# A change to a kernel

A Trainium2 kernel in raw Bass. Each change is traced through the code before it is run; then its result is given, and at the end why.

## The inputs

From the reference program:

~~~python
D_MODEL = 1024
BATCH = 1
SEQ = 128
DEPTH = 1
DEC_BATCH = 1
DEC_SEQ = 512
PAST_LEN = 128
F32 = jnp.float32
GRID_W = 64
EPS = 1e-6
FNET_W = 256
FNET_GROUPS = 4
LRU_W = 256
LRU_BLOCKS = 4
LRU_CONV = 4
LRU_C = 8.0
SC_W = 256
SC_CONV = 3
MLA_HEADS = 8
Q_LORA = 384
KV_LORA = 256
NOPE = 64
ROPE = 32
V_DIM = 64
QK_DIM = NOPE + ROPE
MLA_OUT = MLA_HEADS * V_DIM
N_FREQ = ROPE // 4
ROPE_BASE = 10000.0
ATTN_SCALE = QK_DIM ** -0.5
Q_BLOCK = 128
N_BRANCH = 4
IN_WIDTHS = (FNET_W, LRU_W, LRU_W, SC_W, SC_W, SC_W, Q_LORA, KV_LORA, ROPE)
D_IN = FNET_W + 2 * LRU_W + 3 * SC_W + Q_LORA + KV_LORA + ROPE
N_GROUPS = 4
EXP_PER_GROUP = 8
N_EXPERTS = N_GROUPS * EXP_PER_GROUP
TOP_K = 2
D_EXPERT = 256
kernel_name = 'hybrid_diffusion_prefix_trunk_step'
~~~

The reference program's inputs, by name, type and shape:

~~~text
x_prompt: float32 [1, 128, 1024]
x_sample: float32 [1, 512, 1024]
cache_ckv: float32 [1, 1, 128, 256]
cache_krope: float32 [1, 1, 128, 32]
state_rglru: float32 [1, 1, 2, 256]
c: float32 [1, 1024]
c_ctx: float32 [1024]
norm1_g: float32 [1, 1024]
norm2_g: float32 [1, 1024]
w_ada: float32 [1, 1024, 6144]
b_ada: float32 [1, 6144]
w_in: float32 [1, 1024, 2208]
lru_conv: float32 [1, 4, 256]
lru_wa: float32 [1, 2, 4, 64, 64]
lru_ba: float32 [1, 2, 256]
lru_wx: float32 [1, 2, 4, 64, 64]
lru_bx: float32 [1, 2, 256]
lru_lam: float32 [1, 2, 256]
sc_conv: float32 [1, 3, 256]
g_qa: float32 [1, 384]
w_qb: float32 [1, 384, 8, 96]
g_kva: float32 [1, 256]
w_kvb: float32 [1, 256, 8, 128]
g_qn: float32 [1, 96]
g_kn: float32 [1, 96]
w_pf: float32 [1, 256, 1024]
w_pl: float32 [1, 256, 1024]
w_ps: float32 [1, 256, 1024]
w_pm: float32 [1, 512, 1024]
w_gate: float32 [1, 1024, 4096]
w_out: float32 [1, 1024, 1024]
w_gr: float32 [1, 1024, 4]
b_gr: float32 [1, 4]
w_er: float32 [1, 1024, 32]
b_er: float32 [1, 32]
w1: float32 [1, 32, 1024, 256]
w3: float32 [1, 32, 1024, 256]
w2: float32 [1, 32, 256, 1024]
~~~

## The kernel

This version passes the check below. Parts that the changes do not touch are left out, as marked.

~~~python
from contextlib import ExitStack
import numpy as np
import concourse.bass as bass
from concourse import mybir
P = 128
D = 1024
KD = D // P
NLAT = 512
NCTX = 128
NT = NLAT + NCTX
TT = NT // P
LT = NLAT // P
PAST = 128
KEYS = NT + PAST
KT = KEYS // P
H = 8
NOPE, ROPE, VD = 64, 32, 64
QK = NOPE + ROPE
# ... lines 19 to 23 left out
ATTN_SCALE = float(QK) ** -0.5
# ... lines 25 to 39 left out
XLAT, XCTX = 2, 2 + NLAT + 3
XW = XCTX + NCTX + 1
SLAT, SCTX = 1, 1 + NLAT + 2
SW = SCTX + NCTX + 1
RING = 4096
# ... lines 45 to 50 left out
AX = mybir.AxisListType
def columns(parts):
    at, where = 0, {}
    for name, width in parts:
        where[name] = (at, at + width)
        at += width
    return where, at
COLS, NCOLS = columns([("b_ada", ADA), ("g1", KD), ("g2", KD), ("conv", 8), ("sc", 6), ("ba", 4), ("bx", 4),
                       ("lam", 4), ("g_qa", 3), ("g_kva", 2), ("h0", 4), ("gq", 1), ("gk", 1)])
CONST, NCONST = columns([("ident", P), ("tri", P), ("cos", LT * HALF), ("sin", LT * HALF), ("rev4", NG),
                         ("rev8", NE8), ("ebase", NE), ("xio", NX), ("tok", TT), ("cs64", 2 * P),
                         ("dftc", 2 * P)])
# ... lines 63 to 69 stand in the diff
FRONT += [(n, 1) for n in ("xl0", "xl1", "c0", "c1", "ar4", "xs0", "xs1", "gl0", "gl1", "ar5", "l00r", "l00i", "b0",
                           "l01r", "l01i", "b1", "l10r", "l10i", "uf0", "l11r", "l11i", "uf1", "ar6",
                           "fa0", "fa1", "fa2", "fa3", "fa4", "fy0", "fy1", "ar7",
# ... lines 73 to 77 left out
JOB = {n: i for i, (n, _) in enumerate(FRONT)}
def filled_count(name):
    return JOB[name] + 1
def drained_count(n):
    return sum(d for i, (_, d) in enumerate(FRONT[:n + 1]) if i % 4 == n % 4)
LAST_IN_SLOT = [drained_count(max(i for i in range(len(FRONT)) if i % 4 == s)) for s in range(4)]
RING_USES = [f"ada{i}" for i in range(4)]
RING_USES += ["win0", "ada4", "win1", "ada5", "win2", "ada6", "dft", "ada7", "qkvA", "qkvB"]
RING_USES += [f"ada{i}" for i in range(8, ADA_CHUNKS)] + ["wkv", "wq"]
# ... lines 87 to 93 stand in the diff
def build(nc, a, out):
    ctx = ExitStack()
    with ctx:
        def sb(name, n, dt=F32):
            return ctx.enter_context(nc.sbuf_tensor(name, [P, n], dt))
        def sem(name):
            return ctx.enter_context(nc.semaphore(name))
        def view(t, at, *shape):
            v = t[:, at:at + int(np.prod(shape))]
            if len(shape) == 1:
                return v
            names = "abcd"[:len(shape)]
            return v.rearrange(f"p ({' '.join(names)}) -> p {' '.join(names)}",
                               **{x: s for x, s in zip(names[1:], shape[1:])})
        psum = ctx.enter_context(nc.psum_tensor("psum", [P, 4, 1024], F32))
        r_w = sb("r_w", 2 * RING)
        wring = [r_w[:, 0:RING], r_w[:, RING:2 * RING]]
        xg = view(r_w, EW, 2, D)
        yab = view(r_w, 0, YAB, 2, D)
        r_h = sb("r_h", KD * NT)
        h1T = view(r_h, 0, KD, NT)
        x1 = view(r_h, 0, TT, D)
        r_a = sb("r_a", H * KEYS)
        xtok = view(r_a, 0, TT, D)
        kT = view(r_a, 0, H, KEYS)
        r_bv = sb("r_bv", KD * NT + 5 * QKV)
        r_b, r_v = r_bv[:, 0:KD * NT], r_bv[:, KD * NT:KD * NT + 5 * QKV]
        adarow = view(r_b, 0, 4 * D)
        qT = view(r_b, 0, H, NT)
# ... lines 123 to 125 left out
        r_c = sb("r_c", 2 * XW + 2 * SW + 6 * NT)
        xl_pad = view(r_c, 0, 2, XW)
        cs_pad = view(r_c, 2 * XW, 2, SW)
        zoff = 2 * XW + 2 * SW
# ... lines 130 to 146 stand in the diff
        h2_early = view(r_v, 0, H2_EARLY, D)
        kr_tok = view(sb("r_kr", KT * ROPE), 0, KT, ROPE)
        kr_rot = view(sb("r_krr", KT * ROPE), 0, KT, ROPE)
        rot = view(sb("r_rot", 4 * P), 0, 4, P)
        r_ckv = sb("r_ckv", 2 * KEYS)
        ckvT = view(r_ckv, 0, 2, KEYS)
        r_d = sb("r_d", 4 * NT)
        af = view(r_d, 0, TT, 512)
        qcT = view(r_d, 0, 3, NT)
        oT = view(r_d, 0, 4, NT)
        r_ys = sb("r_ys", 6 * NT + 4 * D)
# ... lines 158 to 163 left out
        convt = sqbuf[:, 0:XW]
# ... lines 165 to 167 left out
        gtmp = sqbuf[:, 0:NT]
        g1_row, a2_row, b2_row, g2_row = (view(r_y, 0, 2, D), view(r_s, 0, 2, D), view(r_s, 2 * D, 2, D),
                                          view(r_d, 0, 2, D))
        r_lru = sb("lruw", 8 * P)
        lruw = view(r_lru, 0, 8, P)
        h2 = [h2_early[:, t, :] for t in range(H2_EARLY)] + [view(r_ckv, 0, D), view(r_lru, 0, D)]
        wexp = [r_a[:, 0:EW], r_c[:, 0:EW], r_w[:, 0:EW], r_ys[:, 0:EW]]
# ... lines 175 to 178 left out
        w_r = view(sb("w_r", KD * LOGITS), 0, KD, LOGITS)
        cols = sb("cols", NCOLS)
        consts = sb("consts", NCONST)
        rows = sb("rows", NROWS)
        tinys = sb("tinys", NTINY)
        cond = view(sb("cond", 2 * KD), 0, KD, 2)
        scond = view(sb("scond", 2 * KD), 0, KD, 2)
        ada = view(sb("ada", ADA * 2), 0, ADA, 2)
        mod1 = view(sb("mod1", KD * 2), 0, KD, 2)
        rowsrc = view(sb("rowsrc", 8 * KD), 0, 8, KD)
        rowsT = sb("rowsT", P)
        ones = sb("ones", P)
        ebase = sb("ebase", NE)
        ints = sb("ints", 3 * TT + NX + 1 + PAIRS + 1 + SLOTS // C, I32)
# ... lines 193 to 200 left out
        at = 0
        for n, w in (("lg", TT * LOGITS), ("e4", TT * NG), ("q4", TT * NG), ("og", TT * NG), ("mul", TT * NE),
                     ("ein", TT * NE8), ("q8", TT * NE8), ("o1", TT * NE8), ("o2", TT * NE8), ("m1", TT * NE),
                     ("m2", TT * NE), ("msum", (2 * TT + 1) * NE), ("pre", TT * NE), ("t3", TT * NE), ("gmax", TT),
                     ("gw", TT), ("mm", TT), ("v1", TT), ("v2", TT), ("ed", TT), ("sl", TT), ("n", NE), ("ovn", NE),
                     ("incl", NE), ("db", NE), ("one", NE), ("cmp", NX * NE), ("xe", NX)):
            R[n] = (at, at + w)
            at += w
        assert at <= 5 * QKV
# ... lines 210 to 213 left out
        def col(name, i=0, n=1):
            return cols[:, COLS[name][0] + i:COLS[name][0] + i + n]
# ... lines 216 to 219 left out
        def tiny(name, i=0, n=None):
            lo, hi = TINY[name]
            return tinys[:, lo + i:(lo + i + n) if n else hi]
        def spread(ap, axis, n):
            v = ap.unsqueeze(axis)
            shape = list(v.shape)
            shape[axis] = n
            return v.broadcast_to(shape)
# ... lines 228 to 233 stand in the diff
        y_d = nc.dram_tensor("y_scratch", [SLOTS, D], F32, kind="Internal").ap()
        loaded = {n: sem("loaded_" + n) for n in ("cond", "cols", "x", "consts", "rows", "lruw", "ckv", "krc", "wr",
# ... lines 236 to 240 left out
        s_set = sem("memsets_done")
# ... lines 242 to 258 left out
        s_yl = sem("yl_ready")
# ... lines 260 to 271 left out
        s_S = sem("scores_filled")
        s_nmx = sem("max_ready")
        s_prob = sem("probs_ready")
        s_T = sem("probT_filled")
# ... lines 276 to 283 stand in the diff
        s_gth = sem("gate_ready")
        s_mrg = sem("branch_taken")
# ... lines 286 to 332 left out
        def stepper(eng, s):
            n = [0]
            def step(ins):
                n[0] += 1
                ins.then_inc(s, 1)
                eng.wait_ge(s, n[0])
            return step
        def take(eng, name):
            eng.wait_ge(filled, filled_count(name))
            return psum[:, JOB[name] % 4, :]
        def drain(name):
            return drained[JOB[name] % 4]
# ... lines 345 to 350 stand in the diff
            return wring[n % 2]
        y_main = y_d[0:MAIN, :].rearrange("(p c) d -> p c d", c=PAIRS)
# ... lines 353 to 355 left out
        def _(sp):
            def load(name, dst, src):
                sp.dma_start(dst, src).then_inc(loaded[name], 16)
            def ring_free(name):
                n = USE[name] - 2
                if n < 0:
                    return
                before = RING_USES[n]
                last = {"win0": "c1", "win1": "gl1", "win2": "uf1", "dft": "fy1", "qkvA": "qkv4",
                        "qkvB": "qkv4", "wkv": "vk5", "wq": "q4"}.get(before, before.replace("ada", "ar"))
                sp.wait_ge(filled, filled_count(last))
            def ring(name, src):
                ring_free(name)
# ... lines 369 to 380 left out
            load("ckv", ckvT[:, :, NT:KEYS], a["ckv_cache"].rearrange("p (k n) -> p k n", k=2))
# ... lines 382 to 396 left out
            def gate_weights(m, s):
                sp.dma_start(wring[(GATE0 + s) % 2], a["w_gate"][bass.ds(m + s, 1), :, :]
# ... lines 399 to 408 stand in the diff
            sp.dma_start(out["krope"], kr_tok[:, LT, :]).then_inc(s_out, 16)
# ... lines 410 to 415 stand in the diff
            def load_w2(e):
                sp.dma_start(wexp[e % 4][:, W13:EW], a["w_e"][e, :, W13:EW]).then_inc(w2_loaded[e % 4], 16)
# ... lines 418 to 420 left out
            with sp.Fori(2, KD - 1, 2) as m:
                for s in range(2):
                    sp.wait_ge(s_R, (m + (s - 1)) * 4)
                    gate_weights(m, s)
# ... lines 425 to 431 left out
            for i, (n, dst) in enumerate((("g1r", g1_row), ("a2r", a2_row), ("b2r", b2_row), ("g2r", g2_row))):
# ... lines 433 to 468 left out
        def _(pe):
            mm, flip = nc.tensor.matmul, nc.tensor.transpose
# ... lines 471 to 475 left out
            def both(o, w, x, **flags):
                mm(o[:, 0:NLAT], w, x[:, 0:NLAT], **flags)
# ... lines 478 to 484 left out
            def modulation_T(name, first, last):
                o = begin(name)
                wait_drained(pe, *[f"ar{ch}" for ch in range(first, last)])
# ... lines 488 to 538 left out
            w = ring_wait(pe, "dft").rearrange("p (t s n) -> p t s n", t=LT, s=2)
# ... lines 540 to 550 left out
            def qkv(t):
                o = begin(f"qkv{t}")
                for k in range(KD):
                    w = ring_wait(pe, "qkvA" if k < 4 else "qkvB")[:, (k % 4) * QKV:(k % 4 + 1) * QKV]
                    x = h1T[:, k, t * P:(t + 1) * P]
                    mm(o[:, 0:512], x, w[:, 0:512], start=(k == 0), stop=(k == KD - 1))
                    ins = mm(o[:, 512:QKV], x, w[:, 512:QKV], start=(k == 0), stop=(k == KD - 1))
                ins.then_inc(filled, 1)
            def latents_T(t):
                o = begin(f"ct{t}")
                pe.wait_ge(s_qn, t + 1)
                for i in range(CT):
                    ins = flip(o[:, i * P:(i + 1) * P], qkv_tok[:, t, i * P:(i + 1) * P], ident)
# ... lines 564 to 575 left out
            flip(o[0:8 * KD, 0:P], rowsrc.rearrange("p i k -> p (i k)"), ident).then_inc(filled, 1)
            def keys_values(t):
# ... lines 578 to 582 left out
                for k in range(2):
                    for n in range(2):
                        ins = mm(o[:, n * 512:(n + 1) * 512], ckvT[:, k, t * P:(t + 1) * P],
                                 w[:, k, n * 512:(n + 1) * 512], start=(k == 0), stop=(k == 1))
                ins.then_inc(filled, 1)
            def queries(t):
                o = begin(f"q{t}")
                w = ring_wait(pe, "wq")[:, 0:3 * H * QK].rearrange("p (k n) -> p k n", k=3)
                for k in range(3):
                    x = qcT[:, k, t * P:(t + 1) * P]
                    mm(o[:, 0:512], x, w[:, k, 0:512], start=(k == 0), stop=(k == 2))
                    ins = mm(o[:, 512:H * QK], x, w[:, k, 512:H * QK], start=(k == 0), stop=(k == 2))
                ins.then_inc(filled, 1)
            def heads_T(name, n):
                o = begin(name)
                pe.wait_ge(s_tok, n + 1)
                for h in range(H):
                    ins = flip(o[0:QK, h * P:(h + 1) * P], tokbuf[:, n % 2, h, :], ident)
                ins.then_inc(filled, 1)
            keys_values(0)
            for t in range(1, KT):
                keys_values(t)
                heads_T(f"kt{t - 1}", t - 1)
            queries(0)
            heads_T("kt5", KT - 1)
            for t in range(1, TT):
                queries(t)
                heads_T(f"qt{t - 1}", KT + t - 1)
            heads_T("qt4", KT + TT - 1)
            for s in range(4):
                pe.wait_ge(drained[s], LAST_IN_SLOT[s])
            def scores(i):
                h, t = UNITS[i]
                if i >= 2:
# ... lines 617 to 659 stand in the diff
            inputs = [yf[:, 0], yf[:, 1], yl[:, 0], yl[:, 1], ys[:, 0], ys[:, 1]] + [oT[:, i] for i in range(4)]
            with pe.Fori(0, KD - 1, 2) as m:
                for s in range(2):
# ... lines 663 to 665 left out
                    for b, (lo, hi) in enumerate(BRANCH):
# ... lines 667 to 675 left out
            def output_half(t, half):
                w = ring_wait(pe, "woutA" if half == 0 else "woutB")
                for k in range(4 * half, 4 * half + 4):
                    for n in range(2):
                        ins = mm(psum[:, t % 2, n * 512:(n + 1) * 512], merged[:, k, t * P:(t + 1) * P],
# ... lines 681 to 687 left out
            def h2_T(t):
# ... lines 689 to 691 left out
                for k in range(KD):
                    ins = flip(psum[:, 3, k * P:(k + 1) * P], h2[t][:, k * P:(k + 1) * P], ident)
                ins.then_inc(s_ht, 1)
            def logits(t):
                pe.wait_ge(s_htd, t + 1)
                for k in range(KD):
                    ins = mm(psum[:, 2, t * LOGITS:(t + 1) * LOGITS], h2T[:, k, t * P:(t + 1) * P], w_r[:, k, :],
# ... lines 699 to 740 left out
            def project(halves, y):
                for n in range(2):
                    for f in range(2):
                        for lo, w, hid in halves:
                            at = W13 + f * D + n * 512
# ... lines 746 to 789 left out
        def _(act):
            step = stepper(act, act_step)
            A = nc.scalar.activation
            act.wait_ge(loaded["cond"], 16)
            A(scond, cond, ACT.Tanh, scale=0.5).then_inc(s_aact, 1)
            act.wait_ge(s_lam, 1)
            A(tiny("lr"), tiny("lm"), ACT.Exp, scale=-1.0).then_inc(s_aact, 1)
            act.wait_ge(loaded["x"], 16)
            for t in range(TT):
                if t:
                    act.wait_ge(s_sq1, t)
                A(sqx, xtok[:, t, :], ACT.Square, scale=D ** -0.5, accum_out=tiny("ss1", t, 1)).then_inc(s_sq1, 1)
            def take_rows(ch):
                A(adarow[0:2, ch % 4 * 512 + 2048 * (ch >= 8):ch % 4 * 512 + 2048 * (ch >= 8) + 512],
                  take(act, f"ar{ch}")[0:2, 0:512], ACT.Copy).then_inc(drain(f"ar{ch}"), 1)
# ... lines 805 to 807 left out
            for k in range(0, KD, 2):
                o = take(act, f"xt{k}")
                A(h1T[:, k, 0:NLAT], o[:, 0:NLAT], ACT.Identity, bias=ada[:, k, 0:1], scale=mod1[:, k, 0:1])
                A(h1T[:, k, NLAT:NT], o[:, NLAT:NT], ACT.Identity, bias=ada[:, k, 1:2],
                  scale=mod1[:, k, 1:2]).then_inc(drain(f"xt{k}"), 1)
            def copy_z(n):
                o = take(act, n)
                kind, j = n[:-1], int(n[-1])
                if kind == "xl":
                    A(xl_pad[:, j, XLAT:XLAT + NLAT], o[:, 0:NLAT], ACT.Copy)
                    A(xl_pad[:, j, XCTX:XCTX + NCTX], o[:, NLAT:NT], ACT.Copy).then_inc(drain(n), 1)
                    return
                if kind == "gl":
                    A(yf[:, j, :], o[:, 0:NT], ACT.Square)
                A({"gl": gl, "c": c_sb, "b": b_sb, "uf": uf}[kind][:, j, :], o[:, 0:NT], ACT.Copy) \
                    .then_inc(drain(n), 1)
            def lru_act(n):
# ... lines 825 to 828 left out
                A(lt[:, 0, :], o[:, 0:NT], ACT.Tanh, bias=tiny("hb", n, 1), scale=0.5) \
                    .then_inc(drain(f"l{d}{j}r"), 1)
                o = take(act, f"l{d}{j}i")
                A(lt[:, 1, :], o[:, 0:NT], ACT.Tanh, bias=tiny("hb", 4 + n, 1), scale=0.5) \
                    .then_inc(drain(f"l{d}{j}i"), 1)
                wait_drained(act, f"l{d}{j}r")
                step(A(lt[:, 2, :], lt[:, 0, :], ACT.Exp, bias=tiny("nsp4", n, 1), scale=tiny("nsp4", n, 1)))
                A(lt[:, 0, :], lt[:, 0, :], ACT.Tanh, bias=tiny("sp4", n, 1), scale=tiny("sp4", n, 1))
                A(lt[:, 3, :], lt[:, 2, :], ACT.Square).then_inc(s_lact, 1)
            def lru_root(n):
                act.wait_ge(s_ldve, 3 * n + 1)
                A(lt[:, 3, :], lt[:, 3, :], ACT.Sqrt, scale=0.25).then_inc(s_lact, 1)
            act.wait_ge(s_set, 4)
# ... lines 842 to 851 left out
            for j in range(2):
                act.wait_ge(s_gpoly, j + 1)
                A(yf[:, j, :], yf[:, j, :], ACT.Tanh, scale=GELU_C).then_inc(s_gtanh, 1)
# ... lines 855 to 865 left out
            for t in range(TT):
# ... lines 867 to 869 left out
                A(sqbuf[:, 0:QL], o[:, 0:QL], ACT.Square, scale=QL ** -0.5, accum_out=ssq[:, t, 0:1])
                A(sqbuf[:, QL:QL + KVL], o[:, QL:QL + KVL], ACT.Square, scale=KVL ** -0.5,
                  accum_out=ssq[:, t, 1:2]).then_inc(s_ssq, 1)
            def keys_act(t):
                o = take(act, f"vk{t}")
                if t:
                    act.wait_ge(s_krs, t)
                A(sqbuf[:, 0:H * NOPE], o[:, 0:H * NOPE], ACT.Square).then_inc(s_kss, 1)
                A(v_sb[:, t, :], o[:, 512:1024], ACT.Copy).then_inc(drain(f"vk{t}"), 1)
            def keys_T(t):
                o = take(act, f"kt{t}")
                A(kT[0:QK, :, t * P:(t + 1) * P], o[0:QK, :].rearrange("p (h n) -> p h n", h=H), ACT.Copy) \
                    .then_inc(drain(f"kt{t}"), 1)
            def queries_act(t):
                o = take(act, f"q{t}")
                act.wait_ge(s_krs, KT + t)
                A(sqbuf[:, :], o[:, 0:H * QK], ACT.Square).then_inc(s_kss, 1)
# ... lines 887 to 892 left out
                keys_T(t - 1)
            queries_act(0)
            keys_T(KT - 1)
# ... lines 896 to 922 stand in the diff
                    act.wait_ge(s_G, m * 4 + (g + 1))
                    act.wait_ge(s_mrg, m * 4 + (g + 1))
                    A(gth[:, g % 2, :], psum[:, (2 * g) % 4, 0:NT], ACT.Tanh, scale=0.5).then_inc(s_gth, 1)
            def squares(t):
# ... lines 927 to 929 left out
                A(view(r_t, 0, D), x1[:, t, :], ACT.Square, scale=D ** -0.5,
                  accum_out=tiny("ss2", t, 1)).then_inc(s_sq2, 1)
            def take_h2T(t):
                act.wait_ge(s_ht, t + 1)
                A(h2T[:, :, t * P:(t + 1) * P], psum[:, 3, :].rearrange("p (k n) -> p k n", k=KD), ACT.Copy) \
# ... lines 935 to 943 left out
            A(r("e4"), r("e4"), ACT.Exp).then_inc(s_ract, 1)
            act.wait_ge(s_rexp, 2)
            A(r("ed"), r("ed"), ACT.Exp).then_inc(s_ract, 1)
            act.wait_ge(s_slot, 2)
            def take_pair_T(p):
                act.wait_ge(s_xT, p + 1)
                A(xgT[p % 2], psum[:, 0, :].rearrange("p (k n) -> p k n", k=KD), ACT.Copy).then_inc(s_xTd, 1)
            take_pair_T(0)
            for p in range(PAIRS):
                act.wait_ge(s_A, p + 1)
                A(gate_e[:, p % 2, :], psum[:, 1, 0:FE], ACT.Tanh, scale=0.5).then_inc(s_eth, 1)
# ... lines 955 to 959 left out
                A(y_sb[:, p % 2, 0:512], psum[:, 2 + p % 2, 0:512], ACT.Copy).then_inc(s_ya, 1)
# ... lines 961 to 966 left out
                with act.If(n_x > 0):
                    with act.Fori(0, NX) as x:
                        with act.If(x < n_x):
                            act.wait_ge(x_T, x + 1)
                            A(x_xgT, psum[:, 0, :].rearrange("p (k n) -> p k n", k=KD)[:, :, 0:C], ACT.Copy) \
                                .then_inc(x_Td, 1)
                            act.wait_ge(x_A, x + 1)
                            A(x_gate[0:C, :], psum[0:C, 1, 0:FE], ACT.Tanh, scale=0.5).then_inc(x_th, 1)
                            act.wait_ge(x_Y, x + 1)
                            A(x_rows[0:C, :], psum[0:C, 3, :], ACT.Copy).then_inc(x_yd, 1)
# ... lines 977 to 979 left out
            for t in range(TT):
                act.wait_ge(yab_loaded[t % YAB], 32 * (t // YAB + 1))
                A(yab[:, t % YAB, 0, :], yab[:, t % YAB, 0, :], ACT.Copy, scale=tiny("wt", t, 1)).then_inc(s_yw, 1)
        @block.vector
        def _(dve):
            v = nc.vector
# ... lines 986 to 992 stand in the diff
            step(v.scalar_tensor_tensor(out=scond, in0=scond, scalar=1.0, in1=cond, op0=ALU.add, op1=ALU.mult))
            v.tensor_scalar(scond, scond, 0.5, None, ALU.mult).then_inc(s_scond, 1)
            dve.wait_ge(loaded["cols"], 16)
            lam = col("lam", 0, 4)
# ... lines 997 to 1004 left out
            step(v.reciprocal(tiny("ls"), tiny("lp")))
# ... lines 1006 to 1016 left out
            v.tensor_scalar(tiny("hb"), col("ba", 0, 8), 0.5, None, ALU.mult).then_inc(s_sp, 1)
            dve.wait_ge(loaded["consts"], 16)
            base = ebase[:, :].rearrange("p (c b) -> p c b", b=2)
# ... lines 1020 to 1026 stand in the diff
            def take_modulation(name, first, n):
                o = take(dve, name)[:, 0:2 * n].rearrange("p (m c) -> p m c", c=2)
                v.tensor_tensor(ada[:, first:first + n, :], o, spread(col("b_ada", first, n), 2, 2), ALU.add) \
# ... lines 1030 to 1032 left out
            v.scalar_tensor_tensor(out=mod1, in0=ada[:, 8:16, :], scalar=1.0, in1=spread(col("g1", 0, KD), 2, 2),
                                   op0=ALU.add, op1=ALU.mult).then_inc(s_mod1, 1)
            dve.wait_ge(s_mod1, 1)
            for k in range(1, KD, 2):
                o = take(dve, f"xt{k}")
                v.tensor_scalar(h1T[:, k, 0:NLAT], o[:, 0:NLAT], mod1[:, k, 0:1], ada[:, k, 0:1], ALU.mult, ALU.add)
                v.tensor_scalar(h1T[:, k, NLAT:NT], o[:, NLAT:NT], mod1[:, k, 1:2], ada[:, k, 1:2],
                                ALU.mult, ALU.add).then_inc(drain(f"xt{k}"), 1)
            def conv(src, width, taps, w, dst, lat, cx, done):
# ... lines 1042 to 1047 left out
                v.scalar_tensor_tensor(out=dst[:, 0:NLAT], in0=src[:, k:k + NLAT], scalar=w(k),
                                       in1=convt[:, 0:NLAT], op0=ALU.mult, op1=ALU.add)
                at = cx - lat
                v.scalar_tensor_tensor(out=dst[:, NLAT:NT], in0=src[:, at + k:at + k + NCTX], scalar=w(k),
                                       in1=convt[:, at:at + NCTX], op0=ALU.mult, op1=ALU.add).then_inc(done, 1)
            for j in range(2):
                wait_drained(dve, f"xl{j}")
                conv(xl_pad[:, j, :], XW, 4, lambda k: col("conv", 2 * k + j), xc[:, j, :], XLAT, XCTX, s_xc)
                dve.wait_ge(s_xc, j + 1)
            for j in range(2):
                o = take(dve, f"xs{j}")
                wait_drained(dve, f"c{j}")
                v.tensor_tensor(cs_pad[:, j, SLAT:SLAT + NLAT], o[:, 0:NLAT], c_sb[:, j, 0:NLAT], ALU.mult)
                v.tensor_tensor(cs_pad[:, j, SCTX:SCTX + NCTX], o[:, NLAT:NT], c_sb[:, j, NLAT:NT], ALU.mult) \
                    .then_inc(drain(f"xs{j}"), 1)
            for j in range(2):
                wait_drained(dve, f"xs{j}")
                conv(cs_pad[:, j, :], SW, 3, lambda k: col("sc", 2 * k + j), ys[:, j, :], SLAT, SCTX, s_ysc)
# ... lines 1066 to 1070 left out
            def lru_dve(n):
# ... lines 1072 to 1079 left out
                av, bv, h0 = lt[:, 2, :], lt[:, 1, :], col("h0", n)
                if d == 0:
                    v.tensor_tensor_scan(yl[:, j, 0:NLAT], av[:, 0:NLAT], bv[:, 0:NLAT], h0, ALU.mult, ALU.add)
                    v.tensor_tensor_scan(yl[:, j, NLAT:NT], av[:, NLAT:NT], bv[:, NLAT:NT], 0.0, ALU.mult, ALU.add) \
                        .then_inc(s_ldve, 1)
                    dve.wait_ge(s_ldve, 3 * n + 2)
                    v.tensor_copy(tiny("fin", n, 1), yl[:, j, NT - 1:NT]).then_inc(s_fin, 1)
                    dve.wait_ge(s_fin, n + 1)
                    dve.sem_inc(s_ldve, 1)
                else:
# ... lines 1090 to 1092 left out
                    v.tensor_tensor_scan(hv[:, NT - 1:NLAT - 1:-1], av[:, NT - 1:NLAT - 1:-1],
                                         bv[:, NT - 1:NLAT - 1:-1], 0.0, ALU.mult, ALU.add).then_inc(s_ldve, 1)
                    dve.wait_ge(s_ldve, 3 * n + 2)
                    v.tensor_copy(tiny("fin", n, 1), hv[:, NLAT:NLAT + 1]).then_inc(s_fin, 1)
# ... lines 1097 to 1099 left out
                    v.scalar_tensor_tensor(out=yl[:, j, :], in0=yl[:, j, :], scalar=0.5, in1=gl[:, j, :],
                                           op0=ALU.mult, op1=ALU.mult).then_inc(s_yl, 1)
# ... lines 1102 to 1138 left out
            step(v.tensor_reduce(tiny("sskr"), rot.rearrange("p a n -> p (a n)")[:, 0:KT * ROPE]
                                 .rearrange("p (t n) -> p t n", n=ROPE), AX.X, ALU.add))
            v.tensor_scalar(tiny("sskr"), tiny("sskr"), 1.0 / QK, EPS, ALU.mult, ALU.add).then_inc(s_ksq, 1)
            dve.wait_ge(s_ksq, 2)
            take_modulation("ada_b", 16, 32)
            for i in range(2):
                for w, at_ in ((0, 16), (6, 40)):
                    v.tensor_scalar(rowsrc[:, w + i, :], ada[:, at_:at_ + KD, i], 0.5, None, ALU.mult)
                v.scalar_tensor_tensor(out=rowsrc[:, 2 + i, :], in0=ada[:, 32:40, i], scalar=1.0,
                                       in1=col("g2", 0, KD), op0=ALU.add, op1=ALU.mult)
# ... lines 1149 to 1154 left out
            def keys_dve(t):
                o, b = take(dve, f"vk{t}"), t % 2
                if t >= 2:
                    dve.wait_ge(filled, filled_count(f"kt{t - 2}"))
                dve.wait_ge(s_kss, t + 1)
                v.tensor_copy(tokbuf[:, b, :, 0:NOPE], o[:, 0:512].rearrange("p (h n) -> p h n", h=H)) \
                    .then_inc(drain(f"vk{t}"), 1)
                step(v.tensor_reduce(rs[:, b, :], sqbuf[:, 0:512].rearrange("p (h n) -> p h n", h=H), AX.X, ALU.add))
                v.tensor_scalar(rs[:, b, :], rs[:, b, :], 1.0 / QK, tiny("sskr", t, 1), ALU.mult, ALU.add) \
# ... lines 1164 to 1166 left out
                v.tensor_tensor(tokbuf[:, b, :, 0:NOPE], tokbuf[:, b, :, 0:NOPE], spread(rs[:, b, :], 2, NOPE),
                                ALU.mult)
                dve.wait_ge(s_krr, 1)
                v.tensor_tensor(tokbuf[:, b, :, NOPE:QK], spread(kr_rot[:, t, :], 1, H), spread(rs[:, b, :], 2, ROPE),
                                ALU.mult).then_inc(s_tok, 1)
            def queries_dve(t):
                n = KT + t
                o, b = take(dve, f"q{t}"), n % 2
                dve.wait_ge(filled, filled_count(f"kt{n - 2}" if n - 2 < KT else f"qt{n - 2 - KT}"))
                dve.wait_ge(s_kss, n + 1)
                v.tensor_copy(tokbuf[:, b, :, :], o[:, 0:H * QK].rearrange("p (h n) -> p h n", h=H)) \
                    .then_inc(drain(f"q{t}"), 1)
                step(v.tensor_reduce(rs[:, b, :], sqbuf[:, :].rearrange("p (h n) -> p h n", h=H), AX.X, ALU.add))
                v.tensor_scalar(rs[:, b, :], rs[:, b, :], 1.0 / QK, EPS, ALU.mult, ALU.add).then_inc(s_krs, 1)
                dve.wait_ge(s_hr, n + 1)
                wait_drained(dve, f"q{t}")
                v.tensor_tensor(tokbuf[:, b, :, :], tokbuf[:, b, :, :], spread(rs[:, b, :], 2, QK), ALU.mult) \
                    .then_inc(s_qsc, 1)
            def take_queries(t):
                o = take(dve, f"qt{t}")
                v.tensor_scalar(qT[0:QK, :, t * P:(t + 1) * P], o[0:QK, :].rearrange("p (h n) -> p h n", h=H),
                                tiny("gcol")[0:QK, :], None, ALU.mult).then_inc(drain(f"qt{t}"), 1)
            for t in range(KT):
                keys_dve(t)
            queries_dve(0)
            for t in range(1, TT):
                queries_dve(t)
# ... lines 1194 to 1231 stand in the diff
                    s, b = divmod(g, 4)
                    dve.wait_ge(s_gth, m * 4 + (g + 3))
# ... lines 1234 to 1249 left out
            def residual(t):
                k = 0 if t < LT else 1
# ... lines 1252 to 1256 left out
            def modulated(t):
                k = 0 if t < LT else 1
# ... lines 1259 to 1277 left out
            def first_of_max(x, n, m, eq, hot, rev):
                step(v.tensor_tensor(eq, x, spread(m, 2, n), ALU.is_equal))
                step(v.tensor_tensor(eq, eq, spread(const(rev), 1, TT), ALU.mult))
                step(v.tensor_reduce(r("mm"), eq, AX.X, ALU.max))
                step(v.tensor_tensor(hot, eq, spread(r("mm"), 2, n), ALU.is_equal))
            step(v.tensor_reduce(r("gmax"), lg[:, :, 0:NG], AX.X, ALU.max))
# ... lines 1284 to 1286 left out
            step(v.tensor_reduce(r("gw"), r3("e4", NG), AX.X, ALU.add))
            step(v.reciprocal(r("gw"), r("gw")))
# ... lines 1289 to 1314 left out
            step(v.tensor_tensor(tiny("wt", 0, TT), r("v1"), r("gw"), ALU.mult))
            step(v.tensor_tensor(tiny("wt", TT, TT), tiny("wt", 0, TT), r("ed"), ALU.mult))
# ... lines 1317 to 1380 left out
                step(v.scalar_tensor_tensor(out=yab[:, b, 1, :], in0=yab[:, b, 1, :], scalar=tiny("wt", TT + t, 1),
                                            in1=yab[:, b, 0, :], op0=ALU.mult, op1=ALU.add))
# ... lines 1383 to 1385 left out
        def _(pool):
# ... lines 1387 to 1396 left out
            pool.wait_ge(s_set, 4)
# ... lines 1398 to 1423 left out
            flat = rot.rearrange("p a n -> p (a n)")[:, 0:KT * ROPE].rearrange("p (t n) -> p t n", n=ROPE)
            g.tensor_tensor(flat, kr_tok, kr_tok, ALU.mult).then_inc(s_ksq, 1)
            step(g.tensor_tensor(kr_rot, kr_tok, spread(row("gk"), 1, KT), ALU.mult))
# ... lines 1427 to 1429 left out
            rotate(halves, halves, cos, sin, None,
                   lambda x: x[:, 0:LT * HALF].rearrange("p (t n) -> p t n", n=HALF)).then_inc(s_krr, 1)
# ... lines 1432 to 1440 left out
                ins = g.tensor_tensor(tail, tail, spread(row("gq"), 1, H), ALU.mult)
# ... lines 1442 to 1516 left out
def kernel(x_prompt, x_sample, cache_ckv, cache_krope, state_rglru, c, c_ctx,
# ... lines 1518 to 1544 left out
    gate = f(w_gate)[0].reshape(KD, P, 4, KD, P)
# ... lines 1546 to 1570 left out
    ins, given = {}, {}
# ... lines 1572 to 1574 left out
        ins[name] = nc.dram_tensor(f"in_{name}", list(v.shape), F32, kind="ExternalInput").ap()
# ... lines 1576 to 1582 left out
~~~

## The check

Each version is built for the chip and then run in the instruction-level simulator with its race detector on. The run must end, and the outputs must be finite and agree with the reference within bounds. A version can fail by a data race, a semaphore race, a deadlock, NaN or inf, wrong values, a read of memory that it has not written, or a refusal by the build. The simulator fills memory that was never written with NaN and refuses most reads of bytes that still belong to an earlier tile.

## Change 1, to the kernel above

~~~diff
--- before.py
+++ after.py
@@ -63,7 +63,7 @@
 ROWS, NROWS = columns([("gk", ROPE), ("gq", ROPE), ("br", LOGITS)])
 TINY, NTINY = columns([("ss1", TT), ("ss2", TT), ("ssq", 2 * TT), ("sskr", KT), ("rs", 16), ("mhalf", 10),
                        ("sp4", 4), ("nsp4", 4), ("lm", 4), ("lr", 4), ("ls", 4), ("lp", 4), ("lq", 4), ("hb", 8),
-                       ("fin", 4), ("gcol", 1), ("mx", 2), ("nmx", 2), ("rsum", 2), ("rinv", 2), ("wt", 2 * TT),
+                       ("fin", 4), ("gcol", 1), ("nmx", 2), ("rsum", 4 * TT), ("rinv", 4 * TT), ("wt", 2 * TT),
                        ("pause", 4)])
 Z_NAMES = ["xl0", "xl1", "c0", "c1", "xs0", "xs1", "gl0", "gl1", "b0", "b1", "uf0", "uf1"]
 FRONT = [(n, 1) for n in ("ar0", "ar1", "ar2", "ar3", "ada_a")] + [(f"xt{k}", 1) for k in range(KD)]
@@ -87,7 +87,8 @@
 RING_USES += [f"gate{i}" for i in range(KD)] + ["woutA", "woutB"]
 USE = {n: i for i, n in enumerate(RING_USES)}
 GATE0 = USE["gate0"]
-UNITS = [(h, t) for h in range(H) for t in range(TT)]
+UNITS = [(2 * p + j, t) for p in range(H // 2) for t in range(TT) for j in range(2)]
+PER_PAIR = 2 * TT
 H2_EARLY = 3
 YAB = 4
 BRANCH = [(0, 2), (2, 4), (4, 6), (6, 10)]
@@ -130,17 +131,19 @@
         gl = view(r_c, zoff, 2, NT)
         c_sb = view(r_c, zoff + 2 * NT, 2, NT)
         b_sb = view(r_c, zoff + 4 * NT, 2, NT)
-        prob = view(r_c, 0, 2, NT)
-        probT = view(r_c, 2 * NT, 2, NT)
-        o_tok = view(r_c, 4 * NT, TT, H * VD)
+        PT = 2 * LT * NT
+        probT = [view(r, 0, 2, LT, NT) for r in (r_w, r_c)]
+        probT_ctx = [view(r, PT, 2, NCTX) for r in (r_w, r_c)]
+        inv_all = view(r_c, PT + 2 * NCTX, NT)
         r_t = sb("r_t", 2 * H * QK)
+        r_sq = sqbuf = sb("sqbuf", H * QK)
         uf = view(r_t, 0, 2, NT)
         tokbuf = view(r_t, 0, 2, H, QK)
         hT = view(r_t, 0, 2, 2, P)
         gate_e = view(r_t, 2 * FE, 2, FE)
+        prob = [r_t[:, 0:NT], r_t[:, NT:2 * NT], r_sq[:, 0:NT]]
         x_hT_sb = view(r_t, 4 * FE, 2, C)
         x_gate = view(r_t, 4 * FE + 2 * C, FE)
-        sqbuf = sb("sqbuf", H * QK)
         sqx = view(r_v, 0, D)
         qkv_tok = view(r_v, 0, TT, QKV)
         v_sb = view(r_v, 0, KT, H * VD)
@@ -228,6 +231,8 @@
         ident, tri = const("ident"), const("tri")
         ssq = tiny("ssq").rearrange("p (t k) -> p t k", k=2)
         rs = tiny("rs").rearrange("p (b h) -> p b h", b=2)
+        rsum = tiny("rsum").rearrange("p (b t h) -> p b t h", b=2, h=2)
+        rinv = tiny("rinv").rearrange("p (b t h) -> p b t h", b=2, h=2)
         rows_d = nc.dram_tensor("rows_scratch", [8, D], F32, kind="Internal").ap()
         h2_d = nc.dram_tensor("h2_scratch", [NT, D], F32, kind="Internal").ap()
         table_d = nc.dram_tensor("table_scratch", [SLOTS, 1], I32, kind="Internal").ap()
@@ -276,8 +281,8 @@
         s_pT = sem("probT_ready")
         s_V = sem("pv_filled")
         s_ri = sem("sum_inverted")
-        s_o = sem("o_ready")
-        s_oT = sem("oT_filled")
+        s_bc = sem("inverse_spread")
+        s_bcd = sem("inverse_taken")
         s_oTd = sem("oT_ready")
         s_G = sem("gate_filled")
         s_R = sem("branch_filled")
@@ -345,6 +350,13 @@
         def wait_drained(eng, *names):
             for name in names:
                 eng.wait_ge(drain(name), drained_count(JOB[name]))
+        def take_T(eng, i, copy):
+            (h, t), p = UNITS[i], i // PER_PAIR
+            if p >= 2:
+                eng.wait_ge(s_V, p - 1)
+            if t < LT:
+                return copy(probT[p % 2][:, h % 2, t, :], psum[:, 2, 0:NT])
+            return copy(probT_ctx[p % 2][:, h % 2, :], psum[:, 2, 0:NCTX])
         def ring_wait(eng, name):
             n = USE[name]
             eng.wait_ge(ring_loaded[n % 2], 16 * (n // 2 + 1))
@@ -399,10 +411,6 @@
                              .rearrange("a p n -> (a p) n")).then_inc(ring_loaded[(GATE0 + s) % 2], 16)
                 sp.dma_start(wb[:, s], a["w_br"][bass.ds(m + s, 1), :, :]
                              .rearrange("a p (k n) -> (a p) k n", k=10)).then_inc(wb_loaded[s], 16)
-            sp.wait_ge(s_yl, 2)
-            for s in range(2):
-                ring_free(f"gate{s}")
-                gate_weights(0, s)
             sp.wait_ge(s_fin, 4)
             sp.dma_start(out["rglru"], tiny("fin")).then_inc(s_out, 16)
             wait_drained(sp, "ct4")
@@ -410,6 +418,11 @@
             sp.dma_start(out["ckv"].rearrange("p (k t) -> p k t", k=2), ckvT[:, :, NLAT:NT]).then_inc(s_out, 16)
             sp.wait_ge(s_rowsT, 1)
             sp.dma_start(rows_d.rearrange("i (k p) -> (i k) p", p=P), rowsT[0:8 * KD, :]).then_inc(s_rowsd, 16)
+            sp.wait_ge(s_yl, 2)
+            sp.wait_ge(s_V, 3)
+            for s in range(2):
+                ring_free(f"gate{s}")
+                gate_weights(0, s)
             sp.wait_ge(s_oTd, 4)
             def load_w13(e):
                 sp.dma_start(wexp[e % 4][:, 0:W13], a["w_e"][e, :, 0:W13]).then_inc(w13_loaded[e % 4], 16)
@@ -617,43 +630,54 @@
                     pe.wait_ge(s_prob, i - 1)
                 q, o = qT[0:QK, h, t * P:(t + 1) * P], psum[:, i % 2, :]
                 if t < LT:
-                    mm(o[:, 0:512], q, kT[0:QK, h, 0:NLAT], start=True, stop=True)
-                    ins = mm(o[:, 512:640], q, kT[0:QK, h, NT:KEYS], start=True, stop=True)
+                    mm(o[:, 0:NLAT], q, kT[0:QK, h, 0:NLAT], start=True, stop=True)
+                    ins = mm(o[:, NLAT:NT], q, kT[0:QK, h, NT:KEYS], start=True, stop=True)
                 else:
-                    ins = mm(o[:, 0:P], q, kT[0:QK, h, NLAT:NT], start=True, stop=True)
+                    ins = mm(o[:, 0:NCTX], q, kT[0:QK, h, NLAT:NT], start=True, stop=True)
                 ins.then_inc(s_S, 1)
-            def unit_keys(t):
-                return [0, 1, 2, 3, 5] if t < LT else [4]
-            def values(i):
-                h, t = UNITS[i]
-                keys = unit_keys(t)
-                pe.wait_ge(s_pT, i + 1)
-                if i >= 2:
-                    pe.wait_ge(s_o, i - 1)
-                for j, kt in enumerate(keys):
-                    ins = mm(psum[:, 3, (i % 2) * 512:(i % 2) * 512 + VD], probT[:, i % 2, j * P:(j + 1) * P],
-                             v_sb[:, kt, h * VD:(h + 1) * VD], start=(j == 0), stop=(j == len(keys) - 1))
+            def probabilities_T(i):
+                n = TT if UNITS[i][1] < LT else 1
+                pe.wait_ge(s_prob, i + 1)
+                if i:
+                    pe.wait_ge(s_pT, i)
+                if i > PER_PAIR + 1:
+                    pe.wait_ge(s_bcd, (i - 2) // PER_PAIR)
+                for j in range(n):
+                    ins = flip(psum[:, 2, j * P:(j + 1) * P], prob[i % 3][:, j * P:(j + 1) * P], ident)
+                ins.then_inc(s_T, 1)
+            def values(p):
+                pe.wait_ge(s_pT, PER_PAIR * (p + 1))
+                if p:
+                    pe.wait_ge(s_oTd, p)
+                for j, kt in enumerate((0, 1, 2, 3, 5)):
+                    for i in range(2):
+                        at = (2 * p + i) * VD
+                        mm(psum[i * VD:(i + 1) * VD, 3, 0:NLAT], v_sb[:, kt, at:at + VD],
+                           probT[p % 2][:, i, :, j * P:(j + 1) * P], start=(j == 0), stop=(j == LT))
+                for i in range(2):
+                    at = (2 * p + i) * VD
+                    ins = mm(psum[i * VD:(i + 1) * VD, 3, NLAT:NT], v_sb[:, LT, at:at + VD], probT_ctx[p % 2][:, i, :],
+                             start=True, stop=True)
                 ins.then_inc(s_V, 1)
-            scores(0)
-            scores(1)
-            for i, (h, t) in enumerate(UNITS):
-                keys = unit_keys(t)
-                pe.wait_ge(s_prob, i + 1)
-                if i >= 1:
-                    pe.wait_ge(s_pT, i)
-                for j in range(len(keys)):
-                    ins = flip(psum[:, 2, j * P:(j + 1) * P], prob[:, i % 2, j * P:(j + 1) * P], ident)
-                ins.then_inc(s_T, 1)
-                if i >= 1:
-                    values(i - 1)
+            def inverse(p, taken):
+                pe.wait_ge(s_ri, p + 1)
+                pe.wait_ge(s_pT, taken)
+                for t in range(TT):
+                    for i in range(2):
+                        w = rinv[:, p % 2, t, i:i + 1].broadcast_to([P, VD])
+                        ins = mm(psum[i * VD:(i + 1) * VD, 2, t * P:(t + 1) * P], w, ident, start=True, stop=True)
+                ins.then_inc(s_bc, 1)
+            for i in range(2):
+                scores(i)
+            for i in range(len(UNITS)):
                 if i + 2 < len(UNITS):
                     scores(i + 2)
-            values(len(UNITS) - 1)
-            pe.wait_ge(s_o, len(UNITS))
-            for p in range(4):
-                for t in range(TT):
-                    ins = flip(psum[:, p, t * P:(t + 1) * P], o_tok[:, t, p * P:(p + 1) * P], ident)
-                ins.then_inc(s_oT, 1)
+                probabilities_T(i)
+                if i > PER_PAIR and i % PER_PAIR == 1:
+                    values(i // PER_PAIR - 1)
+                    inverse(i // PER_PAIR - 1, i + 1)
+            values(H // 2 - 1)
+            inverse(H // 2 - 1, len(UNITS))
             pe.wait_ge(s_oTd, 4)
             pe.wait_ge(s_yl, 2)
             pe.wait_ge(s_ys, 2)
@@ -896,27 +920,31 @@
             for t in range(1, TT):
                 queries_act(t)
             def exps(i):
-                w = NT if UNITS[i][1] < LT else P
+                (h, t), p = UNITS[i], i // PER_PAIR
+                w = NT if t < LT else NCTX
                 act.wait_ge(s_nmx, i + 1)
-                if i >= 2:
-                    act.wait_ge(s_T, i - 1)
-                    act.wait_ge(s_ri, i - 1)
-                A(prob[:, i % 2, 0:w], psum[:, i % 2, 0:w], ACT.Exp, bias=tiny("nmx", i % 2, 1), scale=ATTN_SCALE,
-                  accum_out=tiny("rsum", i % 2, 1)).then_inc(s_prob, 1)
-            exps(0)
-            exps(1)
+                if i >= 3:
+                    act.wait_ge(s_T, i - 2)
+                if p >= 2:
+                    act.wait_ge(s_ri, p - 1)
+                A(prob[i % 3][:, 0:w], psum[:, i % 2, 0:w], ACT.Exp, bias=tiny("nmx", i % 2, 1),
+                  accum_out=rsum[:, p % 2, t, h % 2:h % 2 + 1]).then_inc(s_prob, 1)
+            def take_inverse(p):
+                act.wait_ge(s_bc, p + 1)
+                if p:
+                    act.wait_ge(s_oTd, p)
+                A(inv_all, psum[:, 2, 0:NT], ACT.Copy).then_inc(s_bcd, 1)
+            for i in range(2):
+                exps(i)
             for i in range(len(UNITS)):
                 if i % 2:
-                    w = NT if UNITS[i][1] < LT else P
                     act.wait_ge(s_T, i + 1)
-                    if i >= 2:
-                        act.wait_ge(s_V, i - 1)
-                    A(probT[:, 1, 0:w], psum[:, 2, 0:w], ACT.Copy).then_inc(s_pT, 1)
+                    take_T(act, i, lambda o, x: A(o, x, ACT.Copy)).then_inc(s_pT, 1)
                 if i + 2 < len(UNITS):
                     exps(i + 2)
-            for p in (0, 2):
-                act.wait_ge(s_oT, p + 1)
-                A(oT[:, p, :], psum[:, p, 0:NT], ACT.Copy).then_inc(s_oTd, 1)
+                if i > PER_PAIR and i % PER_PAIR == 1:
+                    take_inverse(i // PER_PAIR - 1)
+            take_inverse(H // 2 - 1)
             act.sem_inc(s_gth, 2)
             with act.Fori(0, KD - 1, 2) as m:
                 for g in range(8):
@@ -986,7 +1014,7 @@
             step = stepper(dve, dve_step)
             v.memset(ones[:, :], 1.0).then_inc(s_set, 1)
             v.memset(r_c[:, 0:2 * XW + 2 * SW], 0.0).then_inc(s_set, 1)
-            v.memset(tiny("gcol"), 1.0).then_inc(s_set, 1)
+            v.memset(tiny("gcol"), ATTN_SCALE).then_inc(s_set, 1)
             v.memset(tiny("mhalf"), -0.5).then_inc(s_set, 1)
             dve.wait_ge(s_aact, 1)
             dve.wait_ge(loaded["cond"], 16)
@@ -1020,7 +1048,8 @@
             v.tensor_copy(base[:, :, 0], const("xio")[:, 0:PAIRS])
             step(v.tensor_scalar(base[:, :, 1], const("xio")[:, 0:PAIRS], float(PAIRS * C), None, ALU.add))
             dve.wait_ge(s_set, 4)
-            v.tensor_tensor(tiny("gcol")[0:NOPE, :], col("gq")[0:NOPE, :], col("gk")[0:NOPE, :], ALU.mult)
+            v.scalar_tensor_tensor(out=tiny("gcol")[0:NOPE, :], in0=col("gq")[0:NOPE, :], scalar=ATTN_SCALE,
+                                   in1=col("gk")[0:NOPE, :], op0=ALU.mult, op1=ALU.mult)
             dve.wait_ge(s_rstd1, 1)
             for t in range(TT):
                 v.tensor_scalar(xtok[:, t, :], xtok[:, t, :], tiny("ss1", t, 1), None, ALU.mult).then_inc(s_xhat, 1)
@@ -1194,38 +1223,34 @@
                 take_queries(t - 1)
             take_queries(TT - 1)
             def maxima(i):
-                w = NT if UNITS[i][1] < LT else P
+                w = NT if UNITS[i][1] < LT else NCTX
                 dve.wait_ge(s_S, i + 1)
-                step(v.tensor_reduce(tiny("mx", i % 2, 1), psum[:, i % 2, 0:w], AX.X, ALU.max))
-                v.tensor_scalar(tiny("nmx", i % 2, 1), tiny("mx", i % 2, 1), -ATTN_SCALE, None, ALU.mult) \
-                    .then_inc(s_nmx, 1)
-            def take_output(i):
-                h, t = UNITS[i]
-                dve.wait_ge(s_ri, i + 1)
-                dve.wait_ge(s_V, i + 1)
-                v.tensor_scalar(o_tok[:, t, h * VD:(h + 1) * VD], psum[:, 3, (i % 2) * 512:(i % 2) * 512 + VD],
-                                tiny("rinv", i % 2, 1), None, ALU.mult).then_inc(s_o, 1)
-            maxima(0)
-            maxima(1)
-            for i, (h, t) in enumerate(UNITS):
+                v.tensor_reduce(tiny("nmx", i % 2, 1), psum[:, i % 2, 0:w], AX.X, ALU.max,
+                                negate=True).then_inc(s_nmx, 1)
+            def invert(p):
+                dve.wait_ge(s_prob, PER_PAIR * (p + 1))
+                if p >= 2:
+                    dve.wait_ge(s_bc, p - 1)
+                v.reciprocal(rinv[:, p % 2], rsum[:, p % 2]).then_inc(s_ri, 1)
+            def take_output(p):
+                dve.wait_ge(s_V, p + 1)
+                dve.wait_ge(s_bcd, p + 1)
+                v.tensor_tensor(oT[:, p, :], psum[:, 3, 0:NT], inv_all, ALU.mult).then_inc(s_oTd, 1)
+            for i in range(2):
+                maxima(i)
+            for i in range(len(UNITS)):
+                p = i // PER_PAIR
                 if i % 2 == 0:
-                    w = NT if t < LT else P
                     dve.wait_ge(s_T, i + 1)
-                    if i >= 2:
-                        dve.wait_ge(s_V, i - 1)
-                    v.tensor_copy(probT[:, 0, 0:w], psum[:, 2, 0:w]).then_inc(s_pT, 1)
-                dve.wait_ge(s_prob, i + 1)
-                if i >= 2:
-                    dve.wait_ge(s_o, i - 1)
-                v.reciprocal(tiny("rinv", i % 2, 1), tiny("rsum", i % 2, 1)).then_inc(s_ri, 1)
+                    take_T(dve, i, v.tensor_copy).then_inc(s_pT, 1)
                 if i + 2 < len(UNITS):
                     maxima(i + 2)
-                if i >= 1:
-                    take_output(i - 1)
-            take_output(len(UNITS) - 1)
-            for p in (1, 3):
-                dve.wait_ge(s_oT, p + 1)
-                v.tensor_copy(oT[:, p, :], psum[:, p, 0:NT]).then_inc(s_oTd, 1)
+                if p and i % PER_PAIR == 0:
+                    invert(p - 1)
+                if p and i % PER_PAIR == 1:
+                    take_output(p - 1)
+            invert(H // 2 - 1)
+            take_output(H // 2 - 1)
             dve.sem_inc(s_mrg, 2)
             with dve.Fori(0, KD - 1, 2) as m:
                 for g in range(8):
~~~

### Trace

**Step 1. The hunks in order.**
- TINY: `mx` goes, and `rsum` and `rinv` become 4*TT = 20 columns each.
- UNITS: order becomes pair, tile, head of the pair; PER_PAIR = 10.
- Buffers: `probT` and `probT_ctx` in r_w and r_c, `inv_all` in r_c, three `prob` slots in r_t and sqbuf; sqbuf is declared earlier.
- `rsum` and `rinv` get views (b, t, h).
- Semaphores: `s_o` and `s_oT` become `s_bc` and `s_bcd`.
- `take_T` is new.
- SP: the first gate loads move after `s_V >= 3`.
- PE: values per pair into slot 3, `inverse` into slot 2, final transposes gone.
- ACT: `exps`, `take_inverse`.
- DVE: gcol takes ATTN_SCALE; negated max; `invert`, `take_output`.

**Step 2. Do the new views fit, and who still lives there?** XW = 646 and SW = 644, so r_c has 1292 + 1288 + 3840 = 6420 columns. probT takes 2*4*640 = 5120, probT_ctx takes 5120..5376, and inv_all takes 5376..6016. In r_w (8192) the end is 5376. r_t has 1536 columns against 1280 used, and sqbuf has 768 against 640. All fit. SBUF grows by 34 columns, 136 bytes, which is small.

**Step 3. Old contents of these bytes.** r_w held wkv and wq. The last reader is PE `queries(4)`, which precedes the scores. The first probT write waits on `s_T`, from a later PE instruction, and MATMULs complete in program order. tokbuf in r_t is last read by `heads_T("qt4")`. PE then waits `LAST_IN_SLOT` in all four slots before any score, and `exps(0)` waits on `s_nmx`, which follows `s_S`. sqbuf is last read by DVE's reduce in `queries_dve(4)`, ahead of every maximum on the same FIFO queue, and an `s_nmx` wait orders ACT behind it.

r_c first receives probT in pair 1. `gl` (2580..3860) is read by DVE before `s_yl`, and `c_sb` is read by DVE in the xs loop, both earlier in DVE order. `b_sb` (5140..6420) is newly covered by probT_ctx and inv_all. Its reader stands in left-out lines, so that order cannot be read. The earliest write there is the context take of unit 18, well after the front phase, and no printed line shows a late reader.

**Step 4. Can a gate load hit probT[0]?** gate0 is use 20, so it goes to wring[0] and gate1 goes to wring[1], both over r_w. Pairs 0 and 2 use r_w. SP now waits `sp.wait_ge(s_V, 3)`, which is the end of values(2); pair 3 uses r_c. The increment rides on the last matmul of values(2), and the takes of pair 2 preceded it. `ring_free` still waits for vk5 and q4. SP blocks there, but nothing that attention needs is printed behind it. Where wb lies is left out; its load only becomes later.

**Step 5. Scores and prob slots.** scores(i) writes slot i%2 after `s_prob >= i-1`, so exps(i-2) is done, and the maximum before it through `s_nmx`. nmx[i%2] is rewritten only after `s_S >= i+1`, which carries the same wait. exps(3) writes prob[0] after `s_T >= 1`, so T(0) is done; exps(20) writes prob[2] after `s_T >= 18`, so T(17) is done. The distance of three slots holds.

rsum: exps(20) reuses b = 0 after `s_ri >= 1`, and exps(30) reuses b = 1 after `s_ri >= 2`. invert(2) rewrites rinv[0] after `s_bc >= 1`, and invert(3) rewrites rinv[1] after `s_bc >= 2`. All four match the last reader.

**Step 6. PSUM slot 2 by hand.** T(0) needs `s_prob >= 1`. T(1) needs `s_pT >= 1`. At i = 11: T(11) needs `s_pT >= 11`, then values(0), then inverse(0, 12) needs `s_ri >= 1` and `s_pT >= 12`, so the take of unit 11 has ended. T(12) waits `s_bcd >= 10//10 = 1`. T(21) waits 19//10 = 1, and T(22) waits 2, after inverse(1) at i = 21. T(32) waits 3. inverse(3, 40) waits for all takes. No PE write meets an ACT or DVE read in slot 2.

s_pT comes from DVE on even and ACT on odd units. Unit i's take waits `s_T >= i+1`, which PE gives only after `s_pT >= i`, so the increments are chained one by one.

**Step 7. Slot 3 and probT.** values(1) waits `s_oTd >= 1`, values(2) waits 2, and values(3) waits 3. take_output(p) waits `s_V >= p+1`. probT[0] is rewritten from unit 20 under `s_V >= 1`, and probT[1] from unit 30 under `s_V >= 2`. take_inverse(p) waits `s_oTd >= p` before overwriting inv_all. Nothing is left open here.

**Step 8. Is there a cycle around i = 11?** DVE at i = 10 takes unit 10, does maxima(12), and invert(0) needs `s_prob >= 10`. At i = 11 it does maxima(13), which needs scores(13), issued by PE before T(11) and needing `s_prob >= 12` from exps(11). It then blocks in take_output(0) on `s_bcd >= 1`. ACT at i = 11 takes unit 11, does exps(13) on `s_nmx >= 14` (already given), then take_inverse(0) on `s_bc >= 1`. PE gives that with `s_ri` 1 and `s_pT` 12, both available.

At i = 21 the same holds with one more `s_oTd`. At the end, invert(3) comes before take_output(3), PE does values(3) and inverse(3), ACT copies, and DVE brings s_oTd to 4. No cycle.

**Step 9. Do the accumulation groups clear each other?** In slot 3 the two heads interleave in one bank, each with `start=(j == 0)`. Head 0 writes partitions 0..63 and head 1 writes 64..127. The Trainium skill's PSUM page makes the zero region the bank times the quadrants written, so they are independent. Both use all 128 rows and only the column tile differs, so the row-tile collision does not arise. Columns 512..640 lie in the next bank. Outputs are 512 and 128 columns, within a bank. The inverse blocks share a bank but never accumulate.

**Step 10. Values.** Block j of probT holds keys j for the queries of tile t. `[:, i, :, j*P:(j+1)*P]` gives LT x 128 = 512 columns in token order, the same count as the output. Keys (0,1,2,3,5) match the scores' NLAT and NT:KEYS, and context uses tile 4. Result rows are head 2p, then 2p+1, the layout that the old transposes gave. `inverse` computes w.T @ ident, so each row m holds rinv of query n: the right spread over 64 rows per head.

ATTN_SCALE enters once: rows 0..63 through the scalar_tensor_tensor, rows 64..95 through the memset, and the later Exp has no scale. The bias is then minus the maximum of scaled scores. `dve.wait_ge(s_set, 4)` orders memset and rewrite.

**Step 11. Operand rules.** take_output has one PSUM input and one SBUF input. The stationary operand with step 0 and the moving operand of three dims use partitions from dim 0 only. `negate=True` is a keyword whose acceptance the Trainium skill does not say, and no line contradicts it. s_oTd now has one incrementer, DVE, which reaches 4. The later PE wait for 4 covers slots 2 and 3, since take_output(3) waited on `s_bcd >= 4`. The load into r_a after `s_oTd` 4 also follows every score.

**Step 12. Weighing.** No fault follows from the printed lines. The riskiest new access is the gate load over r_w that was probT[0], closed by `sp.wait_ge(s_V, 3)`. Next is slot 2 shared with the inverse, closed by `pe.wait_ge(s_bcd, (i - 2) // PER_PAIR)`. What remains is the unseen reader of b_sb and the builder's view of the new operands. The forecast is a pass.

Verdict before the run: it passes the check (chance of passing: 85 in 100).

### Result

The version passed the check.

## Why change 1 passed

A near version failed with a data race:

~~~text
PsumBankConflict: PSUM bank conflict (core 0): DVE READ(psum) and the earlier PE WRITE(psum) both use PSUM bank 1, partitions 0-31, and nothing orders them: the earlier instruction is PE instruction #673 and engine DVE is only synchronized with PE instructions through #672.
Prior Instruction I-1239 :  PE Matmult out=[dt.float32@psum_set+640:[[4096, 128], [1, 384]]] in=[dt.float32@r_a_set+768:[[6144, 96], [1, 384]], dt.float32@r_bv_set+640:[[8480, 96], [1, 128]]] start_tensor_calc=True stop_tensor_calc=True tile_size=(128, 128) tile_position=(0, 0) 
[cut]
~~~

From that version to this one (the hunks that bear on the fault; 11 others are left out):

~~~diff
--- before.py
+++ after.py
@@ -626,16 +625,14 @@
             for s in range(4):
                 pe.wait_ge(drained[s], LAST_IN_SLOT[s])
-            flat = psum.rearrange("p a b -> p (a b)")
             def scores(i):
                 h, t = UNITS[i]
-                if i >= 3:
-                    pe.wait_ge(s_prob, i - 2)
-                q, at = qT[0:QK, h, t * P:(t + 1) * P], (i % 3) * NT
+                if i >= 2:
+                    pe.wait_ge(s_prob, i - 1)
+                q, o = qT[0:QK, h, t * P:(t + 1) * P], psum[:, i % 2, :]
                 if t < LT:
-                    first = 512 - at % 512
-                    mm(flat[:, at:at + first], q, kT[0:QK, h, 0:first], start=True, stop=True)
-                    ins = mm(flat[:, at + first:at + NT], q, kT[0:QK, h, first:NT], start=True, stop=True)
+                    mm(o[:, 0:NLAT], q, kT[0:QK, h, 0:NLAT], start=True, stop=True)
+                    ins = mm(o[:, NLAT:NT], q, kT[0:QK, h, NT:KEYS], start=True, stop=True)
                 else:
-                    ins = mm(flat[:, at:at + NCTX], q, kT[0:QK, h, NT:KEYS], start=True, stop=True)
+                    ins = mm(o[:, 0:NCTX], q, kT[0:QK, h, NLAT:NT], start=True, stop=True)
                 ins.then_inc(s_S, 1)
             def probabilities_T(i):
@@ -1228,9 +1223,8 @@
                 take_queries(t - 1)
             take_queries(TT - 1)
-            flat = psum.rearrange("p a b -> p (a b)")
             def maxima(i):
                 w = NT if UNITS[i][1] < LT else NCTX
                 dve.wait_ge(s_S, i + 1)
-                v.tensor_reduce(tiny("nmx", i % 3, 1), flat[:, (i % 3) * NT:(i % 3) * NT + w], AX.X, ALU.max,
+                v.tensor_reduce(tiny("nmx", i % 2, 1), psum[:, i % 2, 0:w], AX.X, ALU.max,
                                 negate=True).then_inc(s_nmx, 1)
             def invert(p):
~~~

The easiest place to break is the score slots. PE writes one unit's scores while DVE reduces and ACT exponentiates the previous one. `psum[:, i % 2, :]` gives each unit 1024 fp32 columns, two whole 2 KiB banks, so consecutive units share none. Reuse waits on `pe.wait_ge(s_prob, i - 1)`, behind exps(i-2), which itself waited on `s_nmx`.

The near version packed units at `(i % 3) * NT`. Unit 0 took columns 0 to 640, ending in bank 1, and unit 1 began at 640, in that same bank. For unit 1, `first = 512 - at % 512` is 384. The message's PE write matches: psum+640, 384 columns, r_a+768 (head 1) and r_bv+640 (head 1, tile 0), so it is scores(1). The DVE read is likely maxima(0): `dve.wait_ge(s_S, i + 1)` orders it behind scores(0) only, which fits "through #672" against #673.

The columns are disjoint, yet the message counts the bank and partitions 0-31. The Trainium skill's PSUM page gives the same bank-by-quadrant rule for the chip and reports `PSUM_COLLISION` there. Neither version was run on a chip.

The trace in hindsight. The forecast was right. Step 5 follows the score slots and their waits. No step says that two adjacent units must not share a bank, which is what the near run exposes.

Step 3 is false in "The earliest write there is the context take of unit 18": `take_inverse(0)` writes inv_all, columns 5376 to 6016 inside b_sb, right after i = 11. The context take of unit 18 comes later.

b_sb's reader rests on left-out lines, and "use 20" in step 4 on the unprinted ADA_CHUNKS. The pass settles, for the simulator, the b_sb doubt and the builder's acceptance of `negate=True`.

To carry over. When PSUM regions are packed or resized, list the 2 KiB banks each unit touches, and check that a bank shared by two units has a wait between one unit's PE write and the other's DVE or ACT read, even when their columns are disjoint.
